# A change to a kernel

A Trainium2 kernel in raw Bass. Each change is traced through the code before it is run; then its result is given, and at the end why.

## The inputs

From the reference program:

~~~python
D_MODEL = 1024
BATCH = 1
SEQ = 512
DEPTH = 2
HEAD_DIM = 64
ROPE_DIM = HEAD_DIM // 4
ROPE_THETA = 500000.0
Q_BLOCK = 128
LN_EPS = 1e-5
DIFF_HEADS = 4
NSA_HEADS = 8
NSA_KV_HEADS = 2
NSA_CMP_LEN = 32
NSA_CMP_STRIDE = 16
NSA_CMP_HIDDEN = 256
NSA_SEL_LEN = 64
NSA_TOPK = 8
NSA_WINDOW = 512
NSA_Q_BLOCK = 64
NSA_N_BRANCH = 3
NSA_BIG = 1e4
NEG = -1e30
FOX_HEADS = D_MODEL // HEAD_DIM
FOX_WIDTH = FOX_HEADS * HEAD_DIM
D_FF = 4 * D_MODEL
ALPHA = (2 * DEPTH) ** 0.25
BETA = (8 * DEPTH) ** -0.25
N_EVEN = (DEPTH + 1) // 2
N_ODD = DEPTH // 2
DIFF_QK = DIFF_HEADS * 2 * HEAD_DIM
DIFF_V = DIFF_HEADS * 2 * HEAD_DIM
NSA_Q = NSA_HEADS * HEAD_DIM
NSA_KV = NSA_KV_HEADS * HEAD_DIM
EVEN_SPLITS = (DIFF_QK, DIFF_QK, DIFF_V, NSA_Q, NSA_KV, NSA_KV, NSA_KV, NSA_KV, NSA_KV, NSA_KV, NSA_HEADS * NSA_N_BRANCH)
EVEN_COLS = sum(EVEN_SPLITS)
EVEN_MIX = DIFF_V + NSA_Q
ODD_SPLITS = (FOX_WIDTH, FOX_WIDTH, FOX_WIDTH, FOX_HEADS)
ODD_COLS = sum(ODD_SPLITS)
DEPTH_2 = 1
def setup_inputs(seed=0):
    out = dict(first_inputs(seed))
    for name, value in second_inputs(seed + 1).items():
        if name != "x":
            out[name + "_2"] = value
    return out
def setup_inputs(seed=0):
    import zlib
    import numpy as np
    out = dict(_drawn_inputs(seed))
    spreads = {}
    factors = {'diff_subln': 23.651,
     'nsa_pe': 30.325,
     'nsa_cmp_b1': 56.516,
     'ctx_2': 8.0,
     'c_ctx_2': 8.0,
     'b_ada_2': 4.245,
     'ssd_conv_b_2': 8.0,
     'ssd_dt_bias_2': 3.251,
     'ssd_d_2': 35.161,
     'ssd_norm_w_2': 4.602,
     'pool_scale_2': 8.0,
     'ln1_b_2': 2.776,
     'ffn_conv_b_2': 8.0,
     'ln2_b_2': 2.852,
     'nsa_cmp_w1': 2.95}
    for name, (base, spread) in spreads.items():
        noise = np.random.default_rng([zlib.crc32(name.encode()), seed]).standard_normal(out[name].shape)
        drawn = base * np.exp(spread * noise) if base else spread * noise
        out[name] = __import__('jax').numpy.asarray(drawn.astype(out[name].dtype))
    for name, factor in factors.items():
        out[name] = (out[name] * factor).astype(out[name].dtype)
    return out
~~~

## The kernel

This version passes the check below. Parts that the changes do not touch are left out, as marked.

~~~python
import math
from contextlib import ExitStack
import numpy as np
import concourse.bass as bass
from concourse import mybir
F32 = mybir.dt.float32
F32R = mybir.dt.float32r
ALU = mybir.AluOpType
ACT = mybir.ActivationFunctionType
AX = mybir.AxisListType
P = 128
D = 1024
S = 512
TT = S // P
# ... lines 15 to 21 left out
N_CMP = 31
# ... lines 23 to 33 left out
def shape_constants():
# ... lines 35 to 47 left out
    cmp_end = np.arange(N_CMP) * 16 + 31
# ... lines 49 to 92 left out
class Stages:
    def __init__(self):
        self.total, self.base, self.before, self.own = {}, {}, {}, {}
    def add(self, stage, **counts):
        self.before[stage] = dict(self.total)
# ... lines 98 to 105 left out
def build(nc, A, out, debug=None):
# ... lines 107 to 109 left out
    st.add("cmp", quarters=8, act=4)
# ... lines 111 to 126 left out
    SLAB = {"cmp": (0, 2), "dft": (3, 1)}
# ... lines 128 to 137 left out
    LN_SCALAR = {stage: [("root" if op[:2] == "rc" else "apply", t, op[2:]) for op, t in order if op[:2] in ("rc", "nm")]
                 for stage, order in LN_ORDER.items()}
    def scalar_place(stage, kind, t, mark):
        base = st(stage, "std" if kind == "root" else "norm")
        return base + [x for x in LN_SCALAR[stage] if x[0] == kind].index((kind, t, mark)) + 1
    LN_PLACE = {(stage, *x): st(stage, "ln") + i + 1 for stage, order in LN_ORDER.items() for i, x in enumerate(order)}
    for stage, order in LN_ORDER.items():
        assert len(order) == {"out2": 52, "mlp1": 52, "ln_ctx": 12}.get(stage, 28)
    NORMS = ("out0", "mlp0", "out1", "mlp1", "out2", "ffn2")
    PARTS = {"mlp0": ((16, 16), (16, 16)), "mlp1": ((16, 16), (16, 16))}
    FFN = ffn_order()
    UP_AT = {m: n for n, (kind, m) in enumerate(FFN) if kind == "up"}
    DVE_LOWS = FFN.index(("down1", 2))
    DOWN_AT = {(kind, k): n for n, (kind, k) in enumerate(FFN) if kind != "up"}
    SPLIT0, TILE0, at, tiles_at = {}, {}, 0, 0
    for stage, n, n_tiles in (("proj0", 24, 6), ("out0", 8, 6), ("mlp0", 64, 3), ("proj1", 28, 6), ("out1", 8, 6), ("mlp1", 64, 3), ("w_in", 20, 3), ("out2", 8, 6),
                              ("ffn2", 88, 2)):
        SPLIT0[stage], TILE0[stage] = at, tiles_at
        at, tiles_at = at + n, tiles_at + n_tiles
    FORGET = 1
    CONSTS = 2 * 16
    SMALL_INPUTS = 4 * 16
    GROUPS0 = ([("T", (0, 512), (("V", t, 0, 512), 1.0)) for t in range(TT)]
               + [("F", (m * P, m * P + P), (None, 1.0)) for m in range(4)]
               + [("F", (m * P, m * P + P), (None, -0.125)) for m in range(4)] * 2
               + [("F", (m * P, m * P + P), (("K", 4 + m) if m < 2 else None, 1.0)) for m in range(4)]
# ... lines 164 to 170 stand in the diff
        def sb(name, shape):
            return ctx.enter_context(nc.sbuf_tensor(name + "_sb", shape, F32))
        def pb(name):
            return ctx.enter_context(nc.psum_tensor(name, [P, 512], F32))
        def sem(name):
            return ctx.enter_context(nc.semaphore(name))
        X = sb("X", [P, TT, D])
        with ExitStack() as overlay:
            Hh, Hl, Wh, Wl, XTh, XTl, _, KSr, tabr = (overlay.enter_context(nc.sbuf_tensor(name, shape, F32R)) for name, shape in (
                ("hidden_high", [P, 16, S]), ("hidden_low", [P, 16, S]), ("weights_high", [P, 4, 1024]),
                ("weights_low", [P, 4, 1024]), ("xt_high", [P, KT, S]), ("xt_low", [P, KT, S]), ("under_raw", [P, KT, S]),
                ("staged_even", [P, 4, S]), ("table_rounded", [P, A["table"].shape[1]])))
        wide = sb("wide", [P, 32, S])
        SC = sb("SC", [P, 2, TT, S])
        PT = sb("PT", [P, TT, S])
        qb = sb("qb", [P, 2, S])
        kb = sb("kb", [P, 2, S])
        XT = sb("XT", [P, KT, S])
        ring = sb("ring", [P, 2, 4096])
        KS4 = sb("KS4", [P, 4, S])
        table = sb("table", [P, A["table"].shape[1]])
        raw = ring[:, 1, :].rearrange("p (s q n) -> p s q n", s=2, q=2)
        QT, KTT = wide[:, 0:8, :], wide[:, 8:16, :]
        x_raw = wide[:, 0:8, :]
        V = wide[:, 16:24, :].rearrange("p (t h) n -> p t (h n)", t=TT)
        O = wide[:, 24:32, :].rearrange("p (t h) n -> p t (h n)", t=TT)
# ... lines 197 to 204 left out
        lam = sb("lam", [P, 8])
# ... lines 206 to 227 left out
        rmsq = sb("rmsq", [P, 2, 16])
# ... lines 229 to 231 left out
        def raw_windows(j):
            a = KS4[:, 2 * j, 0:1]
            return bass.AP(tensor=a.tensor, offset=a.offset, ap=[list(a.ap[0]), [2, 16], [S, 2], [16, N_CMP]])
# ... lines 235 to 275 left out
        s_small = sem("vector_small_steps")
# ... lines 277 to 306 left out
        even_means = sem("even_square_means")
        even_inverse = sem("even_means_inverted")
        even_roots = sem("even_roots")
# ... lines 310 to 380 left out
        C2 = dict(bada=16, dt_bias=80, a_log=81, fwd=82, bwd=83, conv=84, conv_b=108, norm=116, pool=120, ffn=122)
# ... lines 382 to 449 left out
        TURNS = [(0, (0, 1)), (1, (0, 1)), (2, (0,)), (2, (1,)), (3, (0,)), (3, (1,))]
# ... lines 451 to 467 left out
        def fox_tensor(pe):
# ... lines 469 to 486 left out
            def turn(n, k):
                t, es = TURNS[k]
# ... lines 489 to 566 left out
        def fox_vector(dve):
# ... lines 568 to 578 left out
            def invert(n, t):
# ... lines 580 to 582 left out
                nc.vector.reciprocal(rsp[:, n % 2, t, :], smp[:, n % 2, t, :]).then_inc(pair_rec, 1)
            def copy(n, k):
                t, es = TURNS[k]
# ... lines 586 to 588 left out
            def mixed_low(n):
                if n < 0:
                    return
                dve.wait_ge(mix_hi, n + 1)
                hi, lo = mixed(n)
                nc.vector.tensor_tensor(out=lo, in0=OB[n % 2][:, :], in1=hi, op=ALU.subtract).then_inc(mix_lo, 1)
# ... lines 595 to 598 left out
            for n in range(N_FOX):
# ... lines 600 to 605 left out
                mixed_low(n - 1)
# ... lines 607 to 616 left out
            mixed_low(N_FOX - 1)
# ... lines 618 to 633 left out
            stage_low(1)
            scale(0, 0)
            scale(0, 1)
            for n in range(N_FOX):
                scale(n, 2)
                stage_low(n + 2)
                scale(n + 1, 0)
                scale(n + 1, 1)
        def fox_rows(sp):
            sp.wait_ge(s_small, SMALL["fox"])
            sp.wait_ge(fox_ones, 5)
            for n in range(N_FOX):
                if n >= 2:
                    sp.wait_ge(pair_scored, 8 * n - 8)
                for e in range(2):
                    for x in range(2):
                        r = e * HD + x
                        sp.dma_start(forget_rows(n)[r:r + 1, :].bitcast(F32),
                                     Hl[2 * n + e:2 * n + e + 1, 14 + x, :].bitcast(F32)).then_inc(fox_c[n % 2], 16)
        N_EVEN, N_DIFF = 12, 4
        PTE = [PTU, X[:, :, :].rearrange("p t (h n) -> p (t h) n", h=2).rearrange("p (u b) n -> p u b n", u=2)]
        CMP_SLAB = [X[:, :, :].rearrange("p t n -> p (t n)"), ring[:, 1, :]]
        TURNS_DIFF = [(t, (0,)) for t in range(TT)]
        KST = Wl[:, 0:2, :].rearrange("p a (b n) -> p (a b) n", b=2)
        FIRST_CMP = 5
        def even_turns(n):
# ... lines 660 to 666 stand in the diff
        def turns_until(n):
            return sum(len(even_turns(m)) for m in range(n))
        def inverts_until(n, c):
            return 6 * min(n, N_DIFF) + 4 * max(0, n - N_DIFF) + (3 if n < N_DIFF else 2) * c
        def slot_of(n):
            return (n - N_DIFF) // 2, (n - N_DIFF) % 2
        def even_staging():
            items = []
            for n in range(N_DIFF):
                items += [(staged(n), 0, QT[:, n, :], max(0, n - 1)), (staged(n), 2, KTT[:, n, :], max(0, n - 1))]
                if n == 2:
                    items += [(KST, 0, KTT[:, 6, :], 0), (KST, 2, KTT[:, 7, :], 0)]
            items += [(staged(0), 0, QT[:, 4, :], 3)]
            return items + [(staged(i), 0, QT[:, 4 + i, :], 2 + 2 * i) for i in range(1, 4)]
        STAGING = even_staging()
        STAGED_FOR = [2, 4, 8, 10, 11, 11, 12, 12, 13, 13, 14, 14]
        def staging_of(n):
            return range(STAGED_FOR[n - 1] if n else 0, STAGED_FOR[n]) if n < N_EVEN else ()
        def even_q(n):
            return staged(n if n < N_DIFF else slot_of(n)[0])[:, 0:2, :]
        def even_k(n):
            return staged(n)[:, 2:4, :] if n < N_DIFF else KST[:, 2 * slot_of(n)[1]:2 * slot_of(n)[1] + 2, :]
        def spread_bank(i):
            return OB[(i + 1) % 2]
        def even_bank(n):
            return OB[0 if n < N_DIFF else slot_of(n)[0] % 2]
        def even_tensor(pe, between):
# ... lines 694 to 709 left out
            def turn(n, k):
# ... lines 711 to 714 left out
                if t == "cmp":
                    pe.wait_ge(s_small, SMALL["pcmp"][es])
# ... lines 717 to 721 left out
                if n < N_DIFF:
                    pe.wait_ge(even_combined, 4 * n + t + 1)
                elif t < 3:
                    pe.wait_ge(even_scaled, 6 * (n - N_DIFF) + 2 * t + es[-1] + 1)
                else:
                    pe.wait_ge(even_scaled_act, 2 * (n - N_DIFF) + es[-1] + 1)
# ... lines 728 to 734 left out
            def attended(n):
# ... lines 736 to 739 left out
                if n < N_DIFF:
                    if n:
                        pe.wait_ge(even_means, n)
                    for b in range(TT):
                        mm = nc.tensor.matmul(ps[:, b * P:S], lhsT=V[:, b, n * P:(n + 1) * P], rhs=PTE[n % 2][:, 0, b, b * P:S],
                                              start=(b == 0), stop=(b == 3))
                else:
                    i, kind = slot_of(n)
                    if kind == 0:
                        if i == 0:
                            pe.wait_ge(even_means, N_DIFF)
                        else:
                            pe.wait_ge(even_normed, i)
                        if i >= 2:
                            pe.wait_ge(even_mix_lo, i - 1)
                    else:
                        nc.tensor.matmul(ps[:, :], lhsT=vcc[:, :], rhs=wide[0:HD, 28 + i, :], start=False, stop=False)
                    for b in range(TT):
                        for e in range(2):
                            c = 512 + kind * P + e * HD
                            mm = nc.tensor.matmul(ps[e * HD:(e + 1) * HD, b * P:S], lhsT=V[:, b, c:c + HD], rhs=PTE[n % 2][:, e, b, b * P:S],
                                                  start=(kind == 0 and b == 0), stop=(kind == 1 and b == 3))
                mm.then_inc(even_out, 1)
            def square_sums(n):
                pe.wait_ge(even_used, 2 * n + 2)
                for t in range(TT):
                    mm = nc.tensor.matmul(even_bank(n)[:, t:t + 1], lhsT=ogf[:, t * P:(t + 1) * P], rhs=ones[:, 0:1], start=True, stop=True)
                mm.then_inc(even_squares, 1)
# ... lines 768 to 774 stand in the diff
                    mm = nc.tensor.matmul(spread_bank(i)[:, t * P:(t + 1) * P], lhsT=rmsq[:, 1, 4 * i + t:4 * i + t + 1].to_broadcast([P, P]),
                                          rhs=ident, start=True, stop=True)
                mm.then_inc(even_spread, 1)
            def then(n, place):
                if (n, place) in between:
                    between[n, place]()
            for t in range(TT):
                scores(0, t)
            then(-1, 3)
            for n in range(N_EVEN):
                scores(n + 1, 0)
                scores(n + 1, 1)
                turn(n, 0)
                turn(n, 1)
                c = comes(n)
                attended(n - 1)
                then(n, 0)
                if c:
                    turn(n, 2)
                then(n, 1)
                scores(n + 1, 2)
                turn(n, 2 + c)
                if n >= N_DIFF:
                    turn(n, 3 + c)
                then(n, 2)
                scores(n + 1, 3)
                for k in range(3 if n < N_DIFF else 4 + c, len(even_turns(n))):
                    turn(n, k)
                then(n, 3)
                if 1 <= n <= N_DIFF:
# ... lines 805 to 814 left out
        def even_scalar(act, between):
# ... lines 816 to 824 left out
                act.wait_ge(even_rec, inverts_until(n, 2))
                for e in range(2):
                    p = pair_scores(n, e, 3)
                    nc.scalar.activation(p, p, ACT.Copy, scale=rsp[:, n % 2, 3, e:e + 1]).then_inc(even_scaled_act, 1)
            def use(n):
                if n < 0 or (n >= N_DIFF and slot_of(n)[1] == 0):
                    return
                act.wait_ge(even_out, n + 1)
                if n < N_DIFF:
                    nc.scalar.activation(wide[:, n, :], even_bank(n)[:, :], ACT.Copy).then_inc(even_used, 1)
                    if n:
                        act.wait_ge(even_squares, n)
                    nc.scalar.activation(ogf, even_bank(n)[:, :], ACT.Square).then_inc(even_used, 1)
                elif slot_of(n)[1]:
                    nc.scalar.activation(mixed(4 + slot_of(n)[0])[0], even_bank(n)[:, :], ACT.Copy).then_inc(even_mix_hi, 1)
            def normed_high(i):
                act.wait_ge(even_normed, i + 1)
                nc.scalar.activation(mixed(i)[0], wide[:, 8 + i, :], ACT.Copy).then_inc(even_normed_hi, 1)
            for t in range(TT):
                exp(0, t)
            for n in range(N_EVEN):
                exp(n + 1, 0)
                exp(n + 1, 1)
                if n >= N_DIFF:
                    scale(n)
                even_high(act, staging_of(n + 2))
# ... lines 851 to 865 stand in the diff
            use(N_EVEN - 1)
        def even_vector(dve, between):
            def least(n, t):
                if n >= N_EVEN:
                    return
                a, b = where["causal"]
                if t == 0 and n >= 2:
                    dve.wait_ge(even_turned, turns_until(n - 1))
                for e in range(2):
                    dve.wait_ge(even_scored, 8 * n + 2 * t + e + 1)
                    nc.vector.tensor_tensor_reduce(
                        out=pair_scores(n, e, t), in0=score_bank(n, e, t), in1=table[:, b - (t + 1) * P:b],
                        scale=1.0, scalar=3.0e38, op0=ALU.add, op1=ALU.min, accum_out=mnp[:, n % 2, t, e:e + 1]).then_inc(even_least, 1)
            def invert(n, c):
                if n >= N_EVEN:
                    return
                at = inverts_until(n, c)
                ts = slice(2 * c, 2 * c + 2)
                s_, r = smp[:, n % 2, ts, :], rsp[:, n % 2, ts, :]
                dve.wait_ge(even_exp, 8 * n + 4 * c + 4)
                if n < N_DIFF:
                    nc.vector.reciprocal(r[:, :, 1:2], s_[:, :, 1:2]).then_inc(even_rec, 1)
                    eps = rmsq[:, 1, 4 * n + 2 * c:4 * n + 2 * c + 2].unsqueeze(2)
                    nc.vector.scalar_tensor_tensor(out=eps, in0=s_[:, :, 0:1], scalar=LN_EPS, in1=s_[:, :, 0:1],
                                                   op0=ALU.mult, op1=ALU.mult).then_inc(even_rec, 1)
                    dve.wait_ge(even_rec, at + 1)
                    nc.vector.scalar_tensor_tensor(out=r[:, :, 0:1], in0=s_[:, :, 0:1], scalar=lam[:, 5:6], in1=r[:, :, 1:2],
                                                   op0=ALU.mult, op1=ALU.mult).then_inc(even_rec, 1)
                else:
                    i, kind = slot_of(n)
                    h = 3 * i + 1 + kind
                    nc.vector.reciprocal(r, s_).then_inc(even_rec, 1)
                    dve.wait_ge(even_rec, at + 1)
                    nc.vector.tensor_tensor(out=r, in0=r, in1=gate[:, ts, h:h + 13:12], op=ALU.mult).then_inc(even_rec, 1)
            def combine(n, t):
                if n >= N_DIFF:
# ... lines 902 to 905 left out
                                               op0=ALU.mult, op1=ALU.add).then_inc(even_combined, 1)
            def copy(n, k):
                t, es = even_turns(n)[k]
                at = turns_until(n) + k
                dve.wait_ge(even_turned, at + 1)
                if t == "cmp":
                    nc.vector.tensor_copy(wide[0:HD, 28 + es, :], TR[at % 2][0:HD, :]).then_inc(even_copied, 1)
                    return
                ps = TR[at % 2][:, 0:len(es) * (t + 1) * P].rearrange("p (u b c) -> p u b c", u=len(es), b=t + 1)
                if n == 1 and k == 0:
                    dve.wait_ge(quarters, st("cmp", "quarters") + 4)
                nc.vector.tensor_copy(PTE[n % 2][:, es[0]:es[-1] + 1, 0:t + 1, t * P:(t + 1) * P], ps).then_inc(even_copied, 1)
            def means(n):
                dve.wait_ge(even_squares, n + 1)
                nc.vector.scalar_tensor_tensor(out=rmsq[:, 0, 4 * n:4 * n + 4], in0=even_bank(n)[:, 0:TT], scalar=1.0 / P,
                                               in1=rmsq[:, 1, 4 * n:4 * n + 4], op0=ALU.mult, op1=ALU.add).then_inc(even_means, 1)
            def normed(i):
                dve.wait_ge(even_spread, i + 1)
                nc.vector.scalar_tensor_tensor(out=wide[:, 8 + i, :], in0=wide[:, i, :], scalar=cols[:, 37:38], in1=spread_bank(i)[:, :],
                                               op0=ALU.mult, op1=ALU.mult).then_inc(even_normed, 1)
            def mixed_low(i):
                dve.wait_ge(even_mix_hi, i + 1)
                hi, lo = mixed(4 + i)
                nc.vector.tensor_tensor(out=lo, in0=OB[i % 2][:, :], in1=hi, op=ALU.subtract).then_inc(even_mix_lo, 1)
            for t in range(TT):
                least(0, t)
            invert(0, 0)
# ... lines 933 to 943 stand in the diff
                invert(n, 1)
                least(n + 1, 1)
                if n < N_DIFF:
                    combine(n, 2)
                    combine(n, 3)
                copy(n, 0)
# ... lines 950 to 955 stand in the diff
                if c:
                    copy(n, 2)
                least(n + 1, 2)
                copy(n, 2 + c)
                if n >= N_DIFF:
                    copy(n, 3 + c)
                least(n + 1, 3)
                if n < N_DIFF:
                    copy(n, 3)
                if n + 1 < N_DIFF:
                    invert(n + 1, 0)
                if n + 1 < N_DIFF:
                    combine(n + 1, 0)
                    combine(n + 1, 1)
# ... lines 970 to 978 stand in the diff
            for n in range(2):
                low_split(dve, nc.vector.tensor_tensor, "out0", n)
            mixed_low(3)
        def even_gpsimd(gp):
            tt = nc.gpsimd.tensor_tensor
            def stage_low(items):
                for j in items:
                    buf, at, src, _ = STAGING[j]
                    gp.wait_ge(even_staged_hi, j + 1)
                    tt(out=buf[:, at + 1, :], in0=src, in1=buf[:, at, :], op=ALU.subtract).then_inc(even_staged_lo, 1)
            def scale(n, t):
                if n < N_DIFF or n >= N_EVEN:
                    return
                gp.wait_ge(even_rec, inverts_until(n, t // 2 + 1))
                for e in range(2):
                    p = pair_scores(n, e, t)
                    nc.gpsimd.tensor_scalar(p, p, rsp[:, n % 2, t, e:e + 1], None, ALU.mult).then_inc(even_scaled, 1)
            def normed_low(i):
                gp.wait_ge(even_normed_hi, i + 1)
                hi, lo = mixed(i)
                tt(out=lo, in0=wide[:, 8 + i, :], in1=hi, op=ALU.subtract).then_inc(even_normed_lo, 1)
            def gelu():
                x_ = hc[:, :, :].rearrange("p a b -> p (a b)")
                a_, b_ = scratch[:, 512:760], scratch[:, 768:1016]
                gp.wait_ge(act_out, 28)
                tt(out=a_, in0=x_, in1=x_, op=ALU.mult).then_inc(gelu_steps, 1)
# ... lines 1005 to 1008 left out
            def gelu_out():
# ... lines 1010 to 1015 left out
                tt(out=hc2.rearrange("p a g n -> p (a g) n")[:, :, 0:N_CMP], in0=a4, in1=x4, op=ALU.mult).then_inc(gelu_steps, 1)
# ... lines 1017 to 1110 left out
        def gpsimd_second(gp, gain_bias):
# ... lines 1112 to 1150 left out
            for c, x in CARRIES:
# ... lines 1152 to 1155 left out
                G2.do(f"hm{c}{x}", tt(out=to.rearrange("p g (h d) -> p g h d", h=4), in0=both_groups(CARRIED[c], x).rearrange("p g (h d) -> p g h d", h=4),
                                      in1=cdec[:, c, 8 * x:8 * x + 8].rearrange("p (g h) -> p g h", g=2).unsqueeze(3).to_broadcast([P, 2, 4, HD]), op=ALU.mult))
            gp.wait_ge(s_two, V2.of("xm11"))
            for t in range(TT):
                G2.do(f"sd{t}", tt(out=XS[:, t, :].rearrange("p (h d) -> p h d", h=8), in0=XS[:, t, :].rearrange("p (h d) -> p h d", h=8),
                                   in1=drow[:, :].unsqueeze(2).to_broadcast([P, 8, HD]), op=ALU.mult))
# ... lines 1162 to 1205 left out
        def tensor_second(pe, stage_start, slab_wait, token_slab, token_slab_by_tile, normalized, first_quarters):
# ... lines 1207 to 1296 left out
            def decay_exponents(h):
                rows_of = [slice(x * HD, (x + 1) * HD) for x in range(2)]
                for x, r in enumerate(rows_of):
# ... lines 1300 to 1302 left out
                    mm_(G[x][:, :], lhsT=ROWOF[r, 0, 8 * x + h:8 * x + h + 1].to_broadcast([HD, P]), rhs=CS2[r, :], start=True, stop=False)
                for c in range(TT):
                    C_ = slice(c * P, (c + 1) * P)
                    for x, r in enumerate(rows_of):
                        mm_(G[x][:, C_], lhsT=CS2[r, C_], rhs=ROWOF[r, 1, 8 * x + h:8 * x + h + 1].to_broadcast([HD, P]), start=False, stop=False)
                for x in range(2):
                    m = mm_(G[x][:, :], lhsT=IDENTR, rhs=NEVER[:, x, :].unsqueeze(1).to_broadcast([P, TT, P]),
# ... lines 1310 to 1441 left out
        def scalar_second(act, normalize):
# ... lines 1443 to 1625 left out
            for g in range(2):
                act.wait_ge(s_two, V2.of(f"si{g}"))
                A2.do(f"ss{g}", ac(ys[:, 2, :, g], ys[:, 0, :, g], ACT.Sqrt))
# ... lines 1629 to 1692 left out
        def vector_second(dve, down_wait, layer_norm, first_half):
# ... lines 1694 to 1746 left out
            V2.do("td", tt(out=totals, in0=ident[0:16, 0:16].unsqueeze(1).to_broadcast([16, TT, 16]),
                           in1=nega[:, 8:12].unsqueeze(2).to_broadcast([16, TT, 16]), op=ALU.mult))
# ... lines 1749 to 1772 left out
            def over(ap, n, d):
                return ap.unsqueeze(2).to_broadcast([P, n, d])
# ... lines 1775 to 1829 left out
            def carried_products(n, t):
                for g in range(2):
# ... lines 1832 to 1836 left out
                    V2.do(f"tm{t}{g}", tt(out=TMP[:, g, :].rearrange("p (x h d) -> p x h d", x=2, h=4),
                                          in0=CARRIED_BANK[t][g][:, :].rearrange("p (x h d) -> p x h d", x=2, h=4),
                                          in1=ecs[:, t, :].rearrange("p (x n) -> p x n", x=2)[:, :, 4 * g:4 * g + 4].unsqueeze(3).to_broadcast([P, 2, 4, HD]),
# ... lines 1840 to 1861 left out
            for g in range(2):
# ... lines 1863 to 1865 left out
                V2.do(f"si{g}", nc.vector.reciprocal(ys[:, 0, :, g], ys[:, 1, :, g]))
# ... lines 1867 to 2074 left out
        def _(pe):
# ... lines 2076 to 2278 left out
            def cmp_hidden(j):
                pe.wait_ge(s_small, SMALL["windows"] + j + 1)
                slab_wait(SLAB["cmp"][0] + j)
# ... lines 2282 to 2300 left out
            def cmp_swap():
                pe.wait_ge(s_small, SMALL["kraw"])
                nc.tensor.matmul(CB[:, P:P + 62], lhsT=tab("swap"), rhs=kcc[:, 0, :], start=True, stop=True).then_inc(s_smallp, 1)
            def cmp_scores(x):
                pe.wait_ge(s_small, SMALL["krope"] + 2 * x)
                for i in range(2):
                    for t in range(TT):
                        c = i * 256 + t * HD
                        mm = nc.tensor.matmul(CB[:, c:c + 2 * N_CMP], lhsT=QT[:, 4 + 2 * x + i, t * P:(t + 1) * P],
# ... lines 2310 to 2342 left out
        def _(act):
            def normalize(stage, src=X, dst=X, then=None, deferred=False):
                def root(t, mark=""):
                    act.wait_ge(ln_dve, LN_PLACE[stage, "rc" + mark, t])
                    nc.scalar.activation(rstd[:, 2, t:t + 1], rstd[:, 1, t:t + 1], ACT.Sqrt).then_inc(ln_std, 1)
# ... lines 2348 to 2395 left out
            def relu(stage, hooks={}):
                n, u = 0, 0
                q, a, h = st(stage, "quarters"), st(stage, "act"), st(stage, "hidden")
                def four(i, first=False):
                    for m in range(4):
# ... lines 2401 to 2407 left out
                        nc.scalar.activation(Hh[:, bass.ds(i * 4 + m, 1), :] if not isinstance(i, int) else Hh[:, m:m + 1, :],
                                             act_buf[m % 2].unsqueeze(1), ACT.Square).then_inc(hid_hi, 1)
# ... lines 2410 to 2429 left out
            for g in range(24):
# ... lines 2431 to 2434 left out
                if g == 8:
                    act.wait_ge(s_const, CONSTS)
                    act.wait_ge(s_small, SMALL["lam"])
                    nc.scalar.activation(lam[:, 2:4], lam[:, 0:2], ACT.Exp).then_inc(s_smalla, 1)
                if g == 20:
                    act.wait_ge(rope_dve, 2 * 5)
                    act.wait_ge(s_small, SMALL["windows"] + 2)
# ... lines 2442 to 2446 left out
                if dst is None:
                    if r >= 2:
                        act.wait_ge(rope_moved[r % 2], 64 * (r // 2))
                        act.wait_ge(rope_cos, r - 1)
                    dst_ap, r = wide[:, 24 + r % 2, :], r + 1
                else:
                    dst_ap = KTT[:, dst[1], :] if dst[0] == "K" else V[:, dst[1], dst[2]:dst[3]]
                nc.scalar.activation(dst_ap, G[g % 4][:, 0:dst_ap.free_size()], ACT.Copy, scale=scale).then_inc(act_out, 1)
            act.wait_ge(act_out, 24)
            nc.scalar.activation(gate[:, :, :], V[:, :, 768:792], ACT.Exp, scale=-1.0).then_inc(s_smalla, 1)
            nc.scalar.activation(csil[:, 0, :, :].rearrange("p a k -> p (a k)"), cols2[:, 0:16], ACT.Exp, scale=-1.0).then_inc(s_smalla, 1)
            act.wait_ge(quarters, 24)
            act.wait_ge(rope_dve, 2 * len(ROPED0))
            even_high(act, staging_of(1))
            def cmp_hidden_out():
                act.wait_ge(quarters, st("cmp", "quarters") + 8)
                nc.scalar.activation(wide[:, 28, :], OB[1][:, :], ACT.Copy).then_inc(s_smalla, 1)
            def cmp_bias():
                act.wait_ge(s_smallp, 1)
                for n in range(4):
                    nc.scalar.activation(hc[:, n, :].rearrange("p (g n) -> p g n", g=2),
                                         OB[1][:, n * HD:(n + 1) * HD].rearrange("p (g n) -> p g n", g=2)[:, :, 0:N_CMP], ACT.Identity, bias=cols[:, n:n + 1]).then_inc(act_out, 1)
            def cmp_tanh():
                act.wait_ge(gelu_steps, 3)
                nc.scalar.activation(scratch[:, 768:1016], scratch[:, 768:1016], ACT.Tanh, scale=math.sqrt(2 / math.pi)).then_inc(s_smalla, 1)
            def cmp_exp(i):
# ... lines 2473 to 2480 stand in the diff
            norm_to_products("mlp0", "x2", "proj1", True)
            q0 = st("proj1", "quarters")
            act.wait_ge(quarters, q0 + FORGET)
            nc.scalar.activation(crow[:, 0, :], G[0][0:16, :], ACT.Identity, bias=cols[0:16, 4:5]).then_inc(act_out, 1)
            for g in range(24):
                for n in ((g + 4,) if g < 16 else range(g + 4, g + 8) if g % 4 == 0 else ()):
                    if n < 28:
                        high_split(act, "proj1", n)
                if g < 16:
                    act.wait_ge(quarters, q0 + FORGET + g + 1)
                else:
                    tile_wait(act, "proj1", FORGET + g // 4 * 4, g // 4 - 4, g % 4)
                if g < 8:
                    o, sc_ = KTT[:, g, :], 1.0
                elif g < 16:
                    o, sc_ = QT[:, g - 8, :], -0.125
                else:
                    o, sc_ = V[:, g % 4, ((g - 16) // 4) * 512:((g - 16) // 4 + 1) * 512], 1.0
                nc.scalar.activation(o, G[(g + 1) % 4][:, :], ACT.Copy, scale=sc_).then_inc(act_out, 1)
                if g == 0:
                    act.wait_ge(s_small, SMALL["fabs"])
                    nc.scalar.activation(crow[:, 2, :], crow[:, 1, :], ACT.Exp, scale=-1.0).then_inc(s_smalla, 1)
                elif g == 1:
                    act.wait_ge(s_smalla, SMALLA["fexp"])
                    nc.scalar.activation(crow[:, 1, :], crow[:, 2, :], ACT.Ln, bias=1.0).then_inc(s_smalla, 1)
                if g == 17:
# ... lines 2507 to 2517 left out
        def _(dve):
            small = [0]
            def step(ins, wait=True):
                small[0] += 1
                ins.then_inc(s_small, 1)
                if wait:
                    dve.wait_ge(s_small, small[0])
            def mark(name, add=0):
                assert SMALL[name] == small[0] + add, (name, SMALL[name], small[0] + add)
# ... lines 2527 to 2600 left out
            def mlp(stage, alpha, ada, hooks={}):
                n, u = 0, 0
                q, h = st(stage, "quarters"), st(stage, "hidden")
                def four(part, i):
                    for m in range(4):
# ... lines 2606 to 2616 left out
                        nc.vector.tensor_tensor(out=Hl[:, at, :], in0=r.unsqueeze(1), in1=Hh[:, at, :],
# ... lines 2618 to 2657 left out
            def layer_norm(stage, eps, src=X, residual_of=None, eps_then=None, hooks={}):
# ... lines 2659 to 2661 left out
                for op, t in LN_ORDER[stage][TT if started else 0:]:
# ... lines 2663 to 2684 left out
                    elif op == "rc":
                        own("ve" + mark, t)
                        ins = nc.vector.reciprocal(r[:, 1, :], r[:, 0, :])
# ... lines 2688 to 2710 left out
            def windows():
                step(nc.vector.memset(ones[:, :], 1.0), wait=False)
                step(nc.vector.memset(vcc[:, :], 0.0), wait=False)
                step(nc.vector.memset(pick[:, :], 0.0))
                step(nc.vector.memset(pick[:, 31:32], 1.0), wait=False)
                step(nc.vector.memset(rows[:, :, :].rearrange("p a (b n) -> p (a b) n", n=32)[:, :, N_CMP:32], 0.0), wait=False)
                step(nc.vector.tensor_tensor(out=fold[:, :], in0=ident[:, 0:HD], in1=ident[:, HD:P], op=ALU.add), wait=False)
                mark("windows")
                dve.wait_ge(cmp_in, 128)
                for j in range(2):
                    pe_ = cols[:, 5 + 16 * j:21 + 16 * j].unsqueeze(2).unsqueeze(3).to_broadcast([P, 16, 2, N_CMP])
                    step(nc.vector.tensor_tensor(out=WIN(j)[:, :, :, 0:N_CMP], in0=raw_windows(j), in1=pe_, op=ALU.add), wait=False)
# ... lines 2723 to 2726 left out
            step(nc.vector.tensor_reduce(lam[:, 0:2], lamrow[:, :, 0, :], AX.X, ALU.add))
            mark("lam")
            step(nc.vector.tensor_scalar(cols[:, 37:38], cols[:, 37:38], 1.0 - LAM_INIT, None, ALU.mult))
            n = 9
            for r, (g, *dst) in enumerate(ROPED0):
                which, idx = dst
                if g == 18:
                    low_splits("proj0", range(n, 21))
                    n = 21
                    windows()
# ... lines 2737 to 2747 left out
            step(nc.vector.memset(PC, 0.0), wait=False)
            dve.wait_ge(rope_dve, 2 * len(ROPED0))
            step(nc.vector.memset(hc2, 0.0), wait=False)
            dve.wait_ge(s_smalla, 1)
            step(nc.vector.tensor_tensor(out=lam[:, 4:5], in0=lam[:, 3:4], in1=lam[:, 2:3], op=ALU.subtract))
            step(nc.vector.tensor_scalar(lam[:, 5:6], lam[:, 4:5], -LAM_INIT, None, ALU.add))
# ... lines 2754 to 2756 left out
            mkt = tab("cmp_mask").rearrange("p (t n) -> p t n", t=TT)
            pcv = PC.rearrange("p i t g n -> p (i t g) n")[:, :, 0:N_CMP]
            CB = OB[1]
            def gates():
                dve.wait_ge(s_smalla, SMALLA["silu"])
                step(nc.vector.tensor_scalar(gate[:, :, :], gate[:, :, :], 1.0, None, ALU.add))
                step(nc.vector.reciprocal(gate[:, :, :], gate[:, :, :]))
                g = gate[:, :, 0:24:3]
                step(nc.vector.tensor_tensor(out=g, in0=g, in1=okt[:, :, 0:1].to_broadcast([P, TT, 8]), op=ALU.mult), wait=False)
                cc = csil[:, 0, :, :].rearrange("p a k -> p (a k)")
                cs_ = csil[:, 1, :, :].rearrange("p a k -> p (a k)")
                step(nc.vector.tensor_scalar(cc, cc, 1.0, None, ALU.add))
                step(nc.vector.reciprocal(cc, cc))
                step(nc.vector.tensor_tensor(out=cs_, in0=cc, in1=cols2[:, 0:16], op=ALU.mult), wait=False)
            def keys_values():
                step(nc.vector.memset(kcc[:, 1, :], 0.0), wait=False)
                dve.wait_ge(s_smallp, 2)
                for g in range(2):
                    r = slice(g * 32, g * 32 + N_CMP)
                    step(nc.vector.tensor_copy(vcc[r, g * HD:(g + 1) * HD], CB[r, HD:P]), wait=False)
                step(nc.vector.tensor_copy(kcc[:, 0, :].rearrange("p (g n) -> p g n", g=2), CB[:, 0:HD].rearrange("p (g n) -> p g n", g=2)[:, :, 0:N_CMP]))
                mark("kraw")
                step(nc.vector.tensor_tensor(out=a_[:, 0:62], in0=kcc[:, 0, :], in1=tab("cmp_cos"), op=ALU.mult), wait=False)
            def key_rope():
                dve.wait_ge(s_smallp, 3)
                step(nc.vector.tensor_tensor(out=b_[:, 0:62], in0=CB[:, P:P + 62], in1=tab("cmp_sin"), op=ALU.mult))
                for g in range(2):
                    r, c = slice(g * HD, (g + 1) * HD), slice(g * N_CMP, (g + 1) * N_CMP)
                    step(nc.vector.tensor_tensor(out=kcc[r, 1, c], in0=a_[r, c], in1=b_[r, c], op=ALU.add), wait=False)
                mark("krope")
            def masked(x):
                dve.wait_ge(s_smallp, 4 + x)
                ps = CB[:, :].rearrange("p (i t c) -> p i t c", i=2, t=TT)
                for g in range(2):
                    step(nc.vector.tensor_tensor(out=PC[:, 2 * x:2 * x + 2, :, g, 0:N_CMP], in0=ps[:, :, :, g * N_CMP:(g + 1) * N_CMP],
                                                 in1=mkt.unsqueeze(1).to_broadcast([P, 2, TT, N_CMP]), op=ALU.add), wait=x + g == 2)
            def least_cmp(i):
                r = slice(8 * i, 8 * i + 8)
# ... lines 2795 to 2803 stand in the diff
                step(nc.vector.tensor_reduce(pcm[:, 1, r], pcv[:, r, :], AX.X, ALU.add))
                step(nc.vector.reciprocal(pcm[:, 0, r], pcm[:, 1, r]))
                for g in range(2):
                    m = [pcm[:, x, r].rearrange("p (t g) -> p t g", t=TT)[:, :, g] for x in range(2)]
                    step(nc.vector.tensor_tensor(out=m[1], in0=m[0], in1=gate[:, :, 12 * g + 3 * i], op=ALU.mult), wait=g == 1)
# ... lines 2809 to 2817 stand in the diff
            mlp("mlp0", ALPHA, 0, between("x2", 8, True))
            xt_low_tile("x2", 8, 2)
            xt_low_tile("x2", 8, 3)
            dve.wait_ge(act_out, st("proj1", "act") + 1)
            step(nc.vector.tensor_scalar(crow[:, 2, :], crow[:, 0, :], -1.0, None, ALU.mult))
            step(nc.vector.tensor_tensor(out=crow[:, 1, :], in0=crow[:, 0, :], in1=crow[:, 2, :], op=ALU.max))
            mark("fabs")
            low_splits("proj1", range(4, 9))
            dve.wait_ge(s_smalla, SMALLA["fexp"])
            step(nc.vector.tensor_scalar(crow[:, 0, :], crow[:, 0, :], 0.0, None, ALU.min))
            dve.wait_ge(s_smalla, SMALLA["fexp"] + 1)
            step(nc.vector.tensor_tensor(out=crow[:, 0, :], in0=crow[:, 0, :], in1=crow[:, 1, :], op=ALU.subtract))
            step(nc.vector.tensor_tensor_scan(out=crow[:, 1, :], data0=crow[:, 0, :], data1=crow[:, 0, :], initial=0.0,
                                              op0=ALU.add, op1=ALU.bypass))
            step(nc.vector.tensor_copy(Hl[0:16, 14, :], crow[:, 1, :]))
            step(nc.vector.tensor_tensor(out=Hl[0:16, 15, :], in0=crow[:, 1, :], in1=Hl[0:16, 14, :], op=ALU.subtract))
            mark("fox")
            low_splits("proj1", range(9, 28))
            fox_vector(dve)
            out_norm("out1", 2, between("x3", 16, True))
            xt_low_tile("x3", 16, 2)
            xt_low_tile("x3", 16, 3)
            mlp("mlp1", ALPHA, 2)
            vector_second(dve, down_wait, layer_norm, first_half)
def slab_layout(w, width=512):
    K, n = w.shape
    w = np.pad(w, ((0, 0), (0, -n % width)))
# ... lines 2845 to 2941 left out
~~~

## The check

Each version is built for the chip and then run in the instruction-level simulator with its race detector on. The run must end, and the outputs must be finite and agree with the reference within bounds. A version can fail by a data race, a semaphore race, a deadlock, NaN or inf, wrong values, a read of memory that it has not written, or a refusal by the build. The simulator fills memory that was never written with NaN and refuses most reads of bytes that still belong to an earlier tile.

## Change 1, to the kernel above

~~~diff
--- before.py
+++ after.py
@@ -164,7 +164,7 @@
                + [("T", (0, 280), (("V", t, 512, 792), 1.0)) for t in range(TT)])
     ROPED0 = ([(4 + g, "k", g) for g in range(4)] + [(8 + g, "q", g) for g in range(8)]
               + [(18, "k", 6), (19, "k", 7)])
-    SMALL = dict(lam=2, windows=9, kraw=25, krope=29, scmp=[35, 42, 49, 56], pcmp=[40, 47, 54, 61], fabs=63, fox=68)
+    SMALL = dict(lam=2, windows=9, kraw=25, krope=29, scmp=[33, 42, 49, 56], pcmp=[40, 47, 54, 61], fabs=63, fox=68)
     SMALLA = dict(silu=3, hid=4, tanh=5, pexp=6, fexp=10)
     ctx = ExitStack()
     with ctx:
@@ -660,7 +660,7 @@
             if n < N_DIFF:
                 return TURNS_DIFF
             if n == FIRST_CMP:
-                return TURNS + [("cmp", 0)]
+                return TURNS[:4] + [("cmp", 0)] + TURNS[4:]
             return TURNS[:2] + [("cmp", n - FIRST_CMP - 1)] * comes(n) + TURNS[2:]
         def comes(n):
             return 1 if FIRST_CMP + 1 < n < FIRST_CMP + 5 else 0
@@ -768,7 +768,7 @@
             def spread(i):
                 pe.wait_ge(even_roots, 1)
                 if i == 0:
-                    pe.wait_ge(s_small, SMALL["krope"] + 4)
+                    pe.wait_ge(s_small, SMALL["krope"] + 6)
                 else:
                     pe.wait_ge(even_mix_lo, i)
                 for t in range(TT):
@@ -851,15 +851,15 @@
                 use(n - 1)
                 if (n, 0) in between:
                     between[n, 0]()
-                if n == 5:
-                    act.wait_ge(even_inverse, 1)
-                    nc.scalar.activation(rmsq[:, 1, :], rmsq[:, 0, :], ACT.Sqrt).then_inc(even_roots, 1)
                 exp(n + 1, 2)
                 exp(n + 1, 3)
                 if (n, 1) in between:
                     between[n, 1]()
-                if n >= 7 and n % 2:
-                    normed_high((n - 7) // 2)
+                if n == 5:
+                    act.wait_ge(even_inverse, 1)
+                    nc.scalar.activation(rmsq[:, 1, :], rmsq[:, 0, :], ACT.Sqrt).then_inc(even_roots, 1)
+                if n >= 6 and n % 2 == 0:
+                    normed_high((n - 6) // 2)
             for n in range(2):
                 high_split(act, "out0", n, first=True)
             normed_high(3)
@@ -933,11 +933,6 @@
             combine(0, 0)
             combine(0, 1)
             for n in range(N_EVEN):
-                if 2 <= n < 2 + N_DIFF:
-                    means(n - 2)
-                if n == 5:
-                    dve.wait_ge(even_means, N_DIFF)
-                    nc.vector.reciprocal(rmsq[:, 0, :], rmsq[:, 0, :]).then_inc(even_inverse, 1)
                 least(n + 1, 0)
                 if (n, 0) in between:
                     between[n, 0]()
@@ -950,6 +945,10 @@
                 copy(n, 1)
                 if n >= N_DIFF - 1:
                     invert(n + 1, 0)
+                if n >= 6 and n % 2 == 0:
+                    normed((n - 6) // 2)
+                if n >= 7 and n % 2:
+                    mixed_low((n - 7) // 2)
                 if (n, 1) in between:
                     between[n, 1]()
                 c = comes(n)
@@ -970,9 +969,11 @@
                 if n >= N_DIFF:
                     for k in range(4 + c, len(even_turns(n))):
                         copy(n, k)
-                if n >= 6 and n % 2 == 0:
-                    mixed_low((n - 6) // 2)
-                    normed((n - 6) // 2)
+                if 1 <= n <= N_DIFF:
+                    means(n - 1)
+                if n == N_DIFF:
+                    dve.wait_ge(even_means, N_DIFF)
+                    nc.vector.reciprocal(rmsq[:, 0, :], rmsq[:, 0, :]).then_inc(even_inverse, 1)
                 if (n, 2) in between:
                     between[n, 2]()
             normed(3)
@@ -2473,8 +2474,8 @@
                 act.wait_ge(s_small, SMALL["scmp"][i])
                 pcv = PC.rearrange("p i t g n -> p (i t g) n")[:, 8 * i:8 * i + 8, 0:N_CMP]
                 nc.scalar.activation(pcv, pcv, ACT.Exp, scale=-1.0).then_inc(s_smalla, 1)
-            even_scalar(act, {(1, 0): cmp_hidden_out, (1, 1): cmp_bias, (2, 0): cmp_tanh, (5, 0): lambda: cmp_exp(0), (6, 0): lambda: cmp_exp(1),
-                             (7, 0): lambda: cmp_exp(2), (8, 0): lambda: cmp_exp(3)})
+            even_scalar(act, {(1, 0): cmp_hidden_out, (1, 1): cmp_bias, (2, 0): cmp_tanh, (4, 1): lambda: cmp_exp(0), (5, 1): lambda: cmp_exp(1),
+                             (6, 1): lambda: cmp_exp(2), (7, 1): lambda: cmp_exp(3)})
             out_splits("out0", 2)
             norm_to_products("out0", "x1", "mlp0", True)
             relu("mlp0")
@@ -2795,9 +2796,6 @@
                 step(nc.vector.tensor_reduce(pcm[:, 0, r], pcv[:, r, :], AX.X, ALU.min))
                 step(nc.vector.tensor_tensor(out=pcv[:, r, :], in0=pcv[:, r, :], in1=pcm[:, 0, r].unsqueeze(2).to_broadcast([P, 8, N_CMP]), op=ALU.subtract), wait=False)
                 assert SMALL["scmp"][i] == small[0]
-            def masked_least():
-                masked(1)
-                least_cmp(0)
             def scaled_cmp(i):
                 r = slice(8 * i, 8 * i + 8)
                 dve.wait_ge(s_smalla, SMALLA["pexp"] + i)
@@ -2809,9 +2807,9 @@
                 step(nc.vector.tensor_tensor(out=pcv[:, r, :], in0=pcv[:, r, :], in1=pcm[:, 1, r].unsqueeze(2).to_broadcast([P, 8, N_CMP]), op=ALU.mult), wait=False)
                 assert SMALL["pcmp"][i] == small[0]
             even_vector(dve, {(0, 1): gates, (3, 1): keys_values, (3, 2): key_rope,
-                              (4, 1): lambda: masked(0), (4, 2): masked_least, (5, 1): lambda: scaled_cmp(0), (5, 2): lambda: least_cmp(1),
-                              (6, 1): lambda: scaled_cmp(1), (6, 2): lambda: least_cmp(2), (7, 1): lambda: scaled_cmp(2),
-                              (7, 2): lambda: least_cmp(3), (8, 1): lambda: scaled_cmp(3)})
+                              (4, 1): lambda: (masked(0), least_cmp(0)),
+                              (5, 1): lambda: (masked(1), scaled_cmp(0), least_cmp(1)), (6, 1): lambda: (scaled_cmp(1), least_cmp(2)),
+                              (7, 1): lambda: (scaled_cmp(2), least_cmp(3)), (8, 1): lambda: scaled_cmp(3)})
             out_norm("out0", 2, between("x1", 0, True))
             xt_low_tile("x1", 0, 2)
             xt_low_tile("x1", 0, 3)
~~~

### Trace

1. The hunks in order:
   - `SMALL["scmp"][0]` goes from 35 to 33.
   - `even_turns(5)` places its `("cmp", 0)` turn at index 4 instead of index 6.
   - `spread(0)` waits on `s_small` at krope+6 instead of krope+4; it writes `OB[1]`.
   - Scalar engine: the Sqrt over `rmsq` moves behind `exp(6, 3)`, and `normed_high` moves from odd n≥7 to even n≥6.
   - Vector: `means` and the `rmsq` reciprocal leave the head of each trip.
   - Vector: `normed` (even n≥6) and `mixed_low` (odd n≥7) now stand before place 1.
   - Vector: `means(n-1)` and the reciprocal stand at the end of trips 1 to 4.
   - Scalar: `cmp_exp(0..3)` moves to (4,1), (5,1), (6,1), (7,1).
   - Vector: `masked_least` is removed, and `masked` and `least_cmp` are regrouped. They touch `PC`, `pcm`, `CB` = `OB[1]` and `s_small`.

2. Counts on `s_small`. After `key_rope` the count is 29.
   - Place (4,1): `masked(0)` adds 2, giving 31, and `least_cmp(0)` adds 2, giving 33 = `scmp[0]`.
   - Place (5,1): `masked(1)` gives 35, `scaled_cmp(0)` adds 5 to give 40 = `pcmp[0]`, and `least_cmp(1)` gives 42 = `scmp[1]`.
   - Later: 47/49, 54/56, 61.

   All the asserts hold.

3. krope+6 is 35, which is the completion of `masked(1)`, the last vector read of the compression scores in `CB`. `spread(0)` targets `OB[(0 + 1) % 2]` = `OB[1]`, the same bank. With the new order 33 would have come too early, and 35 matches. `cmp_scores(1)` waits for 31, which is `masked(0)` complete.

4. The turns of pair 5. `comes(5)` is 0. The tensor side issues turns 0, 1, 2, 3, then k = 4, 5, 6: cmp, (3,(0,)), (3,(1,)). The vector side copies 0, 1, 2, 3 and then `range(4 + c, ...)`, which is 4, 5, 6 as well. The list length is still 7, so `turns_until` is unchanged. The cmp turn waits for `pcmp[0]` = 40, reached in vector place (5,1), ahead of copy 2. No cycle shows here.

5. `means`. Vector trip 1 ends with `means(0)`, which waits `even_squares` ≥ 1. `square_sums(0)` waits `even_used` ≥ 2, which comes from scalar `use(0)` in trip 1, after `attended(0)` in tensor trip 1. The copies of trip 1 are already issued when `means(0)` blocks. For pair 3, `means(3)` comes at the end of trip 4, and `attended(4)` in tensor trip 5 waits `even_means` ≥ 4.

   Is the eps half of `rmsq[:, 1]` complete when `means(3)` reads it? `invert(4, 0)` in trip 3 waits `even_rec` ≥ 25, beyond all 24 increments of pairs 0 to 3. That closes it. The reciprocal waits for `even_means` ≥ 4, and the Sqrt waits for `even_inverse`.

6. Place (4,1) on the Vector engine: `lambda: (masked(0), least_cmp(0))`. `masked(0)` starts with `dve.wait_ge(s_smallp, 4)` and then issues two tensor_tensor instructions into `PC[:, 0:2, :, g, 0:N_CMP]`, for g = 0 and g = 1. Each is a `step(..., wait=x + g == 2)`. With x = 0 the sums are 0 and 1, so both have wait=False: they increment `s_small` to 30 and 31, and the Vector engine does not wait on either.

7. What comes next? `least_cmp(0)` sets `r = slice(8 * i, 8 * i + 8)` = 0:8 and at once issues `tensor_reduce(pcm[:, 0, r], pcv[:, r, :], AX.X, ALU.min)`. `pcv` flattens `PC` as `(i t g) n`, so rows 0 to 7 are i = 0, all four t and both g. These are exactly half of what each of the two preceding writes produces.

8. Does anything order the read behind the writes? The candidates are:
   - `masked` has no later wait when x = 0.
   - `least_cmp` has no wait before its reduce; the printed body runs from `r = slice(...)` straight into it.
   - The reduce's own `step` waits only after the reduce is issued.
   - `s_smallp` ≥ 4 concerns the tensor engine's scores and says nothing of these writes.

   Queue order remains. The Trainium skill's VectorE page says the DRAIN between two Vector instructions does not make a same-engine read-after-write safe: a read of the previous op's tail was measured stale without a semaphore.

9. Was the same pair covered before? The old table ran `masked(0)` at (4,1) and `masked_least` at (4,2). There `masked(1)` ended with x + g = 2, so its step waited `s_small` ≥ 33, behind all four masked writes, and only then came `least_cmp(0)`. The flag `x + g == 2` was written for that order. The new order takes `masked(1)` and its wait out from between writer and reader.

10. The second instruction of `least_cmp(0)`, the in-place subtract over `pcv[:, 0:8]`, follows the reduce's wait for 32, so it is ordered. The unordered accesses are the reduce against the g = 0 and g = 1 writes; g = 1 is the instruction directly in front.

11. The other groups:
    - At (5,1), `masked(1)` writes i = 2, 3 and ends with a wait for 35. Scalar `cmp_exp(0)` works on i = 0, so the two are disjoint.
    - `scaled_cmp(0)` waits for `cmp_exp(0)`, which scalar issues at (4,1) on `s_small` ≥ 33.
    - `least_cmp(1)` reads i = 1, written by `masked(0)` and long since covered by waits.

    All of these are ordered.

12. `normed(0)` now precedes place (6,1). It waits `even_spread` ≥ 1, and `spread(0)` needs `even_roots` from scalar trip 5 and `s_small` ≥ 35 from vector trip 5. The tensor lines that place `spread` are left out, so whether `copy(6, 2)` could be stuck behind a late `spread(0)` cannot be settled. `mixed_low(0)` at n = 7 waits for `use(5)` in scalar trip 6, which comes earlier. `attended(8)` in tensor trip 9 waits `even_mix_lo` ≥ 1, which is reached. Any trouble here would arise from trip 6 on, later than trip 4.

13. Weighing. The one certain fault is in vector trip 4: the reduce reads `PC` while the two adds that fill it are not waited for, on every schedule. The counts, the bank hand-over to `spread(0)` and the moved `rmsq` chain are consistent, and the unseen placement of `spread` is only a later possibility. The race detector should report an unordered write and read of the `PC` bytes.

Verdict before the run: it fails with a data race (chance of passing: 4 in 100).

### Result

The version failed with a data race.

~~~text
RaceCondition: Single-core race (core 0)
READ(wide_sb) without proper synchronization with prior op WRITE(wide_sb) which is DVE instruction #245, but this READ is only synchronized with DVE instructions through #243.
Prior Instruction I-14837 : DVE TensorTensor wait:S[tensor_small_steps]>=4 out=[dt.float32@wide_sb_set+6144:[[16384, 128], [64, 8], [1, 31]]] in=[dt.float32@OB1_set:[[512, 128], [64, 8], [1, 31]], dt.float32@table_sb_set+1916:[[3444, 128], [0, 2], [1, 124]]] op=AluOpType.add  update:S[vector_small_steps]++1
Current Instruction I-14839 : DVE TensorReduce out=[dt.float32@pcm_sb_set:[[64, 128], [1, 8]]] in=[dt.float32@wide_sb_set+6144:[[16384, 128], [32, 8], [1, 31]]] op=AluOpType.min axis=AxisListType.X  update:S[vector_small_steps]++1
~~~

## Trying a fix

Steps 6 to 10 found it: I-14837, DVE #245, is `masked(0)`'s g = 1 write of `wide_sb`; I-14839 is `least_cmp(0)`'s min reduce, synchronized only through #243. `masked` must wait after its second write for either x, since both groups feed the reduce.

~~~diff
--- before.py
+++ after.py
@@ -2791,5 +2791,5 @@
                 for g in range(2):
                     step(nc.vector.tensor_tensor(out=PC[:, 2 * x:2 * x + 2, :, g, 0:N_CMP], in0=ps[:, :, :, g * N_CMP:(g + 1) * N_CMP],
-                                                 in1=mkt.unsqueeze(1).to_broadcast([P, 2, TT, N_CMP]), op=ALU.add), wait=x + g == 2)
+                                                 in1=mkt.unsqueeze(1).to_broadcast([P, 2, TT, N_CMP]), op=ALU.add), wait=g == 1)
             def least_cmp(i):
                 r = slice(8 * i, 8 * i + 8)
~~~

With `wait=g == 1`, the Vector engine waits for `s_small` 31 after both writes of `masked(0)`, before the reduce; `masked(1)` still waits for 35. No increment is added, so every `SMALL` count stands, and the wait depends only on already issued Vector work. The remaining risk is the left-out placement of `spread(0)`: `normed(0)` now precedes the `scaled_cmp(1)` that the cmp turn of pair 6 needs. The other printed orderings hold, so passing is likelier than not. Chance of passing: 80 in 100.

The patched version passed the check.

The run confirms that one wait after the second write cures the fault; the patched version was not run on a chip.

The cause's "`masked(0)`'s g = 1 write" is false: offset 6144 on both lines and `OB1_set` without an offset mark g = 0. The forecast's "cmp turn of pair 6" is false: `comes(6)` is 0, and `scaled_cmp(1)` serves pair 7.

## Why change 1 failed

Each [P, 1] minimum comes from one row of `pcv`, and the rows of both groups lie under the reduce, so it needs the completion of both writes. Before the change, the wait of `masked(1)` for 33 gave that.

The rule comes from the message and the Trainium skill's VectorE page: DRAIN does not make a same-engine read-after-write safe. Chip harm is unclear. The page measured a stale tail of about 32 bf16 columns, and says one intervening op removes the staleness. The g=1 write stands between the named pair, and the i=0 half read here is the first 124 of the 248 elements per partition that the g=1 write produces.

The trace in hindsight. The forecast before the first run was right. Steps 6 to 9 decided it. The message names the g=0 write; step 10 lists both and stresses g=1 as "directly in front", and that second pair is unordered as well, though the message does not name it.

Step 1 is false in "the reciprocal stand at the end of trips 1 to 4": `if n == N_DIFF` puts it in trip 4 only. Step 8 cites the stale tail, which does not by itself reach the i=0 half.

Step 12 rests on left-out lines for where `spread` is placed; the patched version keeps that order and passes, so the doubt is settled for the simulator.

To carry over. When a change moves a Vector reader directly behind writers whose helper waits only under a condition such as `x + g == 2`, evaluate that condition for the call now in front and check that a semaphore wait covers every write it reads.
